# A change to a kernel

A Trainium2 kernel in Tile for eight cores. Each change is traced through the code before it is run; then its result is given, and at the end why.

## The inputs

From the reference program:

~~~python
D_MODEL = 1024
BATCH = 1
SEQ = 1024
DEPTH = 1
CTX_LEN = 256
GRID_W = 64
POOL_WIDTH = D_MODEL
POOL_GROUPS = 4
POOL_GROUP_DIM = POOL_WIDTH // POOL_GROUPS
POOL_WINDOWS = (2, 4, 8, 16)
N_HEADS = 16
QK_NOPE = 128
QK_ROPE = 64
V_DIM = 128
Q_LORA = 256
KV_LORA = 128
MLA_WIDTH = N_HEADS * V_DIM
ROPE_THETA = 10000.0
Q_BLOCK = 128
NORM_EPS = 1e-6
IN_SPLITS = (POOL_WIDTH, POOL_WIDTH, Q_LORA, KV_LORA + QK_ROPE, MLA_WIDTH, D_MODEL, D_MODEL)
IN_WIDTH = sum(IN_SPLITS)
kernel_name = "hybrid_pool_mla_prefix_dit_block"
_drawn_inputs = setup_float32
def setup_float32(seed: int = 0) -> dict:
    key = jax.random.key(0)
    ks = jax.random.split(key, 20)
    f32 = jnp.float32
    n = lambda k, shape, s: jax.random.normal(k, shape, f32) * s
    return {
        "x": n(ks[0], (BATCH, SEQ, D_MODEL), 1.0),
        "c": n(ks[1], (BATCH, D_MODEL), 1.0),
        "ctx": n(ks[2], (BATCH, CTX_LEN, D_MODEL), 1.0),
        "c_ctx": n(ks[3], (D_MODEL,), 1.0),
        "ada_w": n(ks[4], (DEPTH, D_MODEL, 3 * D_MODEL), D_MODEL ** -0.5),
        "ada_b": n(ks[5], (DEPTH, 3 * D_MODEL), 0.02),
        "norm_g": 1.0 + n(ks[6], (DEPTH, D_MODEL), 0.05),
        "w_in": n(ks[7], (DEPTH, D_MODEL, IN_WIDTH), D_MODEL ** -0.5),
        "b_gate": n(ks[8], (DEPTH, 2 * D_MODEL), 0.02),
        "w_pool": n(ks[9], (DEPTH, POOL_GROUPS, POOL_GROUP_DIM, POOL_GROUP_DIM), POOL_GROUP_DIM ** -0.5),
        "pool_scale": 1.0 + n(ks[10], (DEPTH, POOL_WIDTH), 0.1),
        "q_norm_g": 1.0 + n(ks[11], (DEPTH, Q_LORA), 0.05),
        "w_qb": n(ks[12], (DEPTH, Q_LORA, N_HEADS * (QK_NOPE + QK_ROPE)), Q_LORA ** -0.5),
        "kv_norm_g": 1.0 + n(ks[13], (DEPTH, KV_LORA), 0.05),
        "w_kvb": n(ks[14], (DEPTH, KV_LORA, N_HEADS * (QK_NOPE + V_DIM)), KV_LORA ** -0.5),
        "w_proj_pool": n(ks[15], (DEPTH, POOL_WIDTH, D_MODEL), POOL_WIDTH ** -0.5),
        "w_proj_mla": n(ks[16], (DEPTH, MLA_WIDTH, D_MODEL), MLA_WIDTH ** -0.5),
        "w_out": n(ks[17], (DEPTH, D_MODEL, D_MODEL), D_MODEL ** -0.5),
        "final_g": 1.0 + n(ks[18], (D_MODEL,), 0.05),
    }
def setup_float32(seed=0):
    import zlib
    import numpy as np
    out = dict(_drawn_inputs(seed))
    spreads = {}
    factors = {'ctx': 8.0,
     'ada_b': 4.093,
     'norm_g': 2.679,
     'b_gate': 8.0,
     'q_norm_g': 8.0,
     'kv_norm_g': 8.0}
    for name, (base, spread) in spreads.items():
        noise = np.random.default_rng([zlib.crc32(name.encode()), seed]).standard_normal(out[name].shape)
        drawn = base * np.exp(spread * noise) if base else spread * noise
        out[name] = __import__('jax').numpy.asarray(drawn.astype(out[name].dtype))
    for name, factor in factors.items():
        out[name] = (out[name] * factor).astype(out[name].dtype)
    return out
def setup_inputs():
    return {k: jnp.asarray(v).astype(jnp.bfloat16) for k, v in setup_float32(0).items()}
~~~

## The kernel

This version passes the check below. Parts that the changes do not touch are left out, as marked.

~~~python
import contextlib
import numpy as np
from concourse import mybir
import concourse.bass as bass
from concourse.libnrt import PhysicalAddress
from concourse.masks import make_identity
from concourse.replica_groups import get_dma_mask_from_physical, logical_to_physical_core_id
F32 = mybir.dt.float32
BF = mybir.dt.bfloat16
F16 = mybir.dt.float16
AF = mybir.ActivationFunctionType
ALU = mybir.AluOpType
AX = mybir.AxisListType
GROUPS = [list(range(8))]
SYNC = (mybir.DependencyClass.Sync, mybir.DependencyReason.DATA)
def input_shard_spec():
    cores = ("core_a", "core_b", "hbm")
    return {
        "ctx": (None, cores, None),
        "ada_w": (None, None, cores),
        "ada_b": (None, cores),
    }
def _tables():
    grid_w, half = 64, 32
    t_row = np.repeat(np.arange(16, dtype=np.float32), grid_w)
    t_col = np.tile(np.arange(grid_w, dtype=np.float32), 16)
# ... lines 27 to 32 left out
    kt = np.concatenate([cos, sin * sgn], axis=1).astype(np.float32)
# ... lines 34 to 55 left out
def kernel(tc, ins, outs):
    with contextlib.ExitStack() as es:
        E = mybir.EngineType
        es.enter_context(tc.manual_schedule(engines={E.PE, E.DVE, E.Activation, E.SP, E.Pool}))
        _body(tc, ins, outs, es)
def _body(tc, ins, outs, es):
# ... lines 62 to 64 left out
    w_in = ins["w_in"][0].rearrange("(k p) c -> p k c", p=128)
# ... lines 66 to 73 left out
    def s_tile(shape, dt, name):
        return ps0.tile(shape, dt, name=name, tag="s")
    vec = sb.tile([16, 128], BF, name="vec")
    vec1 = sb.tile([11, 128], BF, name="vec1")
    vec2 = sb.tile([11, 128], BF, name="vec2")
    def rows(ap):
        return ap.rearrange("(k p) -> k p", p=128)
    nc.sync.dma_start(out=vec[0:8, :], in_=rows(ins["c"][0]))
    nc.scalar.dma_start(out=vec[8:16, :], in_=rows(ins["c_ctx"]))
    ada = wp.tile([128, 8, 384], BF, name="ada", tag="wch")
# ... lines 84 to 86 left out
    xh = sb.tile([48, 1024], BF, name="xh")
    nc.scalar.dma_start(out=xh[0:32, :], in_=ins["ctx"][0])
    pid = nc.sync.partition_id()
    xo = sb.tile([128, 1024], BF, name="xo")
# ... lines 91 to 94 left out
    wqkv = wp.tile([128, 8, 448], BF, name="wqkv", tag="wch")
    nc.sync.dma_start(out=wqkv[:, 0:4, :], in_=w_in[:, 0:4, 2048:2496])
    ones_b = sb.tile([128, 512], BF, name="ones_b")
    nc.vector.memset(ones_b[:], 1.0)
    def po_alloc(shape, dt, name):
        return psr.tile(shape, dt, name=name, tag="po")
    def sm_alloc(shape, dt, name):
        return psr.tile(shape, dt, name=name, tag="sm")
    def dummies(n, w=512):
        pdm = psr.tile([128, 512], F32, name="pdm", tag="f")
        for _ in range(n):
            nc.tensor.matmul(pdm[:, 0:w], lhsT=ones_b[:, 0:128], rhs=ones_b[:, 0:w], start=True, stop=True, skip_group_check=True)
    dummies(4)
    idb = sb.tile([128, 128], BF, name="idb")
    make_identity(nc, idb[:])
    mhalf = sb.tile([128, 4], F32, name="mhalf")
    nc.gpsimd.memset(mhalf[:], -0.5)
    warm = sb.tile([128, 1], F32, name="warm")
# ... lines 113 to 115 left out
    idh = sb.tile([128, 128], F16, name="idh")
    nc.vector.tensor_copy(idh[:], idb[:])
    st = sb.tile([128, 8], F32, name="st")
    nc.vector.memset(st[:], 1.0)
    s3 = sb.tile([128, 4], F32, name="s3")
    nc.vector.memset(s3[:], 1.0)
    ones_h = sb.tile([128, 128], F16, name="ones_h")
# ... lines 123 to 126 left out
    qrp = sb.tile([128, 16, 128], F16, name="qrp")
    cka = sb.tile([128, 10, 129], F16, name="cka")
    nc.gpsimd.memset(qrp[:], 0.0)
    nc.gpsimd.memset(cka[:, :, 128:129], 1.0)
    def rsqrt(dst, src, eps=1e-6):
        nc.gpsimd.tensor_scalar(src, src, eps, None, ALU.add)
        nc.gpsimd.tensor_tensor(dst, src, mhalf[:, 0:1], ALU.pow)
    pv = s_tile([128, 16], BF, "pv")
    nc.tensor.transpose(pv[:], vec[:], idb[0:16, 0:16])
    vc = sb.tile([128, 16], F32, name="vc")
    nc.vector.tensor_copy(vc[:], pv[:])
    th = sb.tile([128, 16], F32, name="th")
    nc.scalar.activation(th[:], vc[:], AF.Tanh, scale=0.5)
    nc.vector.tensor_scalar(th[:], th[:], 0.5, 0.5, ALU.mult, ALU.add)
    sc = sb.tile([128, 2, 8], F16, name="sc")
# ... lines 142 to 145 left out
    vc1 = sb.tile([128, 11], F32, name="vc1")
# ... lines 147 to 154 left out
    adm = sb.tile([128, 3, 2], F32, name="adm")
    adm_i = nc.vector.tensor_tensor(adm[:], pa[:], vc1[:, 8:11].unsqueeze(2).to_broadcast([128, 3, 2]), ALU.add)
    pv2 = s_tile([128, 11], BF, "pv2")
    nc.tensor.transpose(pv2[:], vec2[:], idb[0:11, 0:11])
    vc2 = sb.tile([128, 11], F32, name="vc2")
    ps_half = sb.tile([128, 8], F32, name="ps_half")
    junk = sb.tile([128, 1024], BF, name="junk")
    junk2 = sb.tile([48, 1024], BF, name="junk2")
    nc.scalar.activation(junk[:], xo[:], AF.Square, scale=1.0 / 32, accum_out=st[:, 0:1])
    adg = sb.tile([128, 8, 6], F32, name="adg")
# ... lines 165 to 172 left out
    dgx = sb.tile([128, 128], F16, name="dgx")
    nc.vector.tensor_scalar(dgx[:], idh[:], st[:, 2:3], None, ALU.mult)
    dgh = sb.tile([48, 48], F16, name="dgh")
    nc.vector.tensor_scalar(dgh[:], idh[0:48, 0:48], st[0:48, 3:4], None, ALU.mult)
    nc.vector.tensor_copy(vc2[:], pv2[:])
    nc.vector.tensor_scalar(ps_half[:], vc2[:, 3:11], 0.5, None, ALU.mult)
    pxo = []
    for ks in ((0, 1, 2), (3, 4, 5, 6), (7,)):
        t = s_tile([128, len(ks), 128], F32, "pxo") if len(ks) > 1 else psr.tile([128, 1, 128], F32, name="pxo7", tag="sm")
        for n, k in enumerate(ks):
            nc.tensor.matmul(t[:, n, :], lhsT=xo[:, k * 128:(k + 1) * 128], rhs=dgx[:], start=True, stop=True)
            pxo.append(t[:, n, :])
    pxh = s_tile([128, 8, 48], F32, "pxh")
    for k in range(8):
        nc.tensor.matmul(pxh[:, k, :], lhsT=xh[:, k * 128:(k + 1) * 128], rhs=dgh[:], start=True, stop=True)
    def held(dma, src):
        tc.add_manual_dep(dma.ins, src.ins.name, mybir.DependencyInfo(*SYNC), reason="exchange goes first")
    held(nc.sync.dma_start(out=wqkv[:, 4:8, :], in_=w_in[:, 4:8, 2048:2496]), adm_i)
    tab = sb.tile([128, 1040], F16, name="tab")
    nc.sync.dma_start(out=tab[:], in_=d_tab[bass.ds(pid, 1)].rearrange("r p t -> (r p) t"))
    wqbt, wkvt = [], []
    for g in range(4):
        t = sb.tile([128, 2, 768], BF, name=f"wqb{g}")
        wqbt.append(t)
        t = sb.tile([128, 1024], BF, name=f"wkv{g}")
        wkvt.append(t)
    def load_g(g):
        d1 = nc.sync.dma_start(out=wqbt[g][:], in_=w_qb[:, :, g * 768:(g + 1) * 768])
        d2 = nc.sync.dma_start(out=wkvt[g][:], in_=ins["w_kvb"][0][:, g * 1024:(g + 1) * 1024])
        return [d1, d2]
    load_g(0)
    load_g(1)
    W = {}
    def load_w(nm, col, k0, dst=None, after=None, ah=0):
        t = dst if dst is not None else wp.tile([128, 8, 512], BF, name="wch", tag="wch")
        src = ins[nm][0].rearrange("(k p) c -> p k c", p=128)[:, k0:k0 + 8, col:col + 512]
        for hh in range(2):
            d = nc.sync.dma_start(out=t[:, hh * 4:(hh + 1) * 4, :], in_=src[:, hh * 4:(hh + 1) * 4, :])
            if after is not None and hh == ah:
                held(d, after)
        W[(nm, col, k0)] = t
    qan = sb.tile([128, 256], F16, name="qan")
    qaT = sb.tile([128, 2, 128], F16, name="qaT")
    qnT = sb.tile([128, 16, 128], F16, name="qnT", tag="A")
    qtT = sb.tile([128, 16, 128], F16, name="qtT")
    wkT = sb.tile([128, 16, 128], BF, name="wkT", tag="G")
    wqr = sb.tile([128, 2, 16, 64], BF, name="wqr", tag="B")
    qraw = sb.tile([128, 8, 128], F16, name="qraw", tag="D")
    rtmp = sb.tile([128, 8, 128], F16, name="rtmp", tag="E")
    ctmp = sb.tile([128, 8, 128], F16, name="ctmp", tag="F")
    bg = sb.tile([16, 128], BF, name="bg")
    bgT = sb.tile([128, 16], F32, name="bgT")
    fg = sb.tile([1, 1024], BF, name="fg")
    rot_t = tab[:, 384:512]
    nc.sync.dma_start(out=bg[:], in_=ins["b_gate"].rearrange("a (k p) -> (a k) p", p=128))
    nc.sync.dma_start(out=fg[:], in_=ins["final_g"].rearrange("(a d) -> a d", a=1))
    def q0(g):
        hs = slice(g * 4, g * 4 + 4)
        for k in range(2):
            nc.gpsimd.tensor_copy(wqr[:, k, hs], wqbt[g][:, k, :].rearrange("p (h c) -> p h c", c=192)[:, :, 128:192])
    def qA(g, alloc, copy):
        pw = alloc([128, 4, 128], BF, "pw")
        for j in range(4):
            nc.tensor.transpose(pw[:, j, :], wkvt[g][:, j * 256:j * 256 + 128], idb[:])
        copy(wkT[:, g * 4:g * 4 + 4, :], pw[:])
    scratch, scratch_rd = [], []
    def qB(g, alloc, copy, js=range(4)):
        pn = alloc([128, len(js), 128], F32, "pn")
        for n, j in enumerate(js):
            for k in range(2):
                m = nc.tensor.matmul(pn[:, n, :], lhsT=wqbt[g][:, k, j * 192:j * 192 + 128], rhs=qaT[:, k, :],
                                 start=(k == 0), stop=(k == 1))
                scratch.append(m.ins)
        scratch_rd.append(copy(qnT[:, g * 4 + js[0]:g * 4 + js[-1] + 1, :], pn[:]))
    def qC(g, alloc, copy, js=range(2)):
        pr = alloc([128, len(js), 128], F32, "pr")
        for n, j in enumerate(js):
            for k in range(2):
                m = nc.tensor.matmul(pr[:, n, :], lhsT=wqr[:, k, g * 4 + 2 * j:g * 4 + 2 * j + 2, :].rearrange("p a c -> p (a c)"),
                                 rhs=qaT[:, k, :], start=(k == 0), stop=(k == 1))
                scratch.append(m.ins)
        scratch_rd.append(copy(qraw[:, g * 2 + js[0]:g * 2 + js[-1] + 1, :], pr[:]))
    def qD(g, alloc, copy, js=range(4)):
        pt = alloc([128, len(js), 128], F32, "pt")
        for n, j in enumerate(js):
            h = g * 4 + j
            nc.tensor.matmul(pt[:, n, :], lhsT=wkT[:, h, :], rhs=qnT[:, h, :], start=True, stop=True)
        copy(qtT[:, g * 4 + js[0]:g * 4 + js[-1] + 1, :], pt[:])
    def qE(g, alloc, act, js=range(2)):
        n = len(js)
        gs = slice(g * 2 + js[0], g * 2 + js[-1] + 1)
        prr = alloc([128, n, 128], F32, "prr")
        nc.tensor.matmul(prr[:], lhsT=rot_t, rhs=qraw[:, gs, :], start=True, stop=True)
        cosb = tab[:, 128:256].unsqueeze(1).to_broadcast([128, n, 128])
        sinb = tab[:, 256:384].unsqueeze(1).to_broadcast([128, n, 128])
        eng = nc.gpsimd if act else nc.vector
        eng.tensor_tensor(ctmp[:, gs, :], qraw[:, gs, :], cosb, ALU.mult)
        if act:
            nc.scalar.copy(rtmp[:, gs, :], prr[:])
            eng.tensor_tensor(rtmp[:, gs, :], rtmp[:, gs, :], sinb, ALU.mult)
        else:
            eng.tensor_tensor(rtmp[:, gs, :], prr[:], sinb, ALU.mult)
        qv = qrp[:].rearrange("p (a two) t -> p a two t", two=2)
        eng.tensor_tensor(qv[0:64, gs, 0, :], ctmp[0:64, gs, :], rtmp[0:64, gs, :], ALU.add)
        eng.tensor_tensor(qv[64:128, gs, 1, :], ctmp[64:128, gs, :], rtmp[64:128, gs, :], ALU.add)
    kall = sb.tile([128, 8, 320], F16, name="kall")
    with tc.collective(replica_groups=GROUPS, shared_outs=[kall[:]], sems=1) as cc:
        AB = sb.tile([128, 2, 8, 2], F32, name="AB")
# ... lines 281 to 284 left out
        for hf in range(2):
            Dg = a1.tile([128, 4, 128], F16, name=f"Dg{hf}")
# ... lines 287 to 289 left out
        hx = sb.tile([128, 8, 176], F16, name="hx")
# ... lines 291 to 294 left out
        tmpc = sb.tile([128, 8, 48], F32, name="tmpc")
# ... lines 296 to 300 left out
        for n, k in enumerate((0, 3, 1, 4, 2, 5, 6, 7)):
            nc.tensor.matmul(pq[:], lhsT=hx[:, k, 8:136], rhs=wqkv[:, k, 256:448], start=(n == 0), stop=(n == 7))
        pc = s_tile([32, 192], F32, "pc")
        for k in range(8):
            nc.tensor.matmul(pc[:], lhsT=hx[:, k, 144:176], rhs=wqkv[:, k, 256:448], start=(k == 0), stop=(k == 7))
        pqq = s_tile([128, 256], F32, "pqq")
        def pqq_mm(ks):
            for k in ks:
                nc.tensor.matmul(pqq[:], lhsT=hx[:, k, 8:136], rhs=wqkv[:, k, 0:256], start=(k == 0), stop=(k == 7))
        pqq_mm(range(5))
        pay = sb.tile([128, 256], F16, name="pay")
        payc = sb.tile([32, 256], F16, name="payc")
        krr = sb.tile([128, 64], F32, name="krr")
        r3 = sb.tile([128, 3], F32, name="r3")
        nc.scalar.activation(junk[:, 0:128], pq[:, 0:128], AF.Square, scale=128 ** -0.5, accum_out=s3[:, 0:1])
        nc.vector.tensor_copy(krr[:], pq[:, 128:192])
        t1 = sb.tile([128, 64], F32, name="t1")
        t2 = sb.tile([128, 64], F32, name="t2")
# ... lines 319 to 328 left out
        rsqrt(r3[:, 1:2], s3[:, 1:2])
        q0(0)
        nc.vector.tensor_copy(pay[:, 192:256], pay[:, 128:192])
        nc.scalar.copy(payc[:, 0:192], pc[:])
        nc.scalar.copy(payc[:, 192:256], payc[:, 128:192])
        dgk = sb.tile([128, 128], F16, name="dgk")
        nc.vector.tensor_scalar(dgk[:], idh[:], r3[:, 0:1], None, ALU.mult)
        dgc = sb.tile([32, 32], F16, name="dgc")
        nc.vector.tensor_scalar(dgc[:], idh[0:32, 0:32], r3[0:32, 1:2], None, ALU.mult)
        ppr = s_tile([128, 160], F32, "ppr")
        ppt = s_tile([128, 160], F32, "ppt")
        nc.tensor.matmul(ppr[:, 0:128], lhsT=pay[:, 128:256], rhs=idh[:], start=True, stop=True)
        nc.tensor.matmul(ppr[:, 128:160], lhsT=payc[:, 128:256], rhs=idh[0:32, 0:32], start=True, stop=True)
        nc.tensor.matmul(ppt[:, 0:128], lhsT=pay[:, 0:128], rhs=dgk[:], start=True, stop=True)
        nc.tensor.matmul(ppt[:, 128:160], lhsT=payc[:, 0:128], rhs=dgc[:], start=True, stop=True)
        pqq_mm(range(5, 8))
        mine = sb.tile([128, 2, 160], F16, name="mine")
        nc.scalar.copy(mine[:, 1, :], ppr[:])
        mine_i = nc.vector.tensor_scalar(mine[:, 0, :], ppt[:], vc2[:, 2:3], None, ALU.mult)
        load_w("w_in", 2496, 0, after=mine_i, ah=1)
        inc = cc.remote_dma_broadcast_einops(kall[:], mine[:].rearrange("p a t -> p (a t)"),
                                             remote_sem=cc.sems[0], repeat="R p f -> S p R f")
        nc.scalar.activation(junk[:, 0:256], pqq[:], AF.Square, scale=1.0 / 16, accum_out=s3[:, 2:3])
        nc.scalar.copy(qan[:], pqq[:])
        rsqrt(r3[:, 2:3], s3[:, 2:3])
        q0(1)
        gbc = sb.tile([128, 1024], F32, name="gbc")
        for hf in range(2):
            pgb = psr.tile([128, 512], F32, name="pgb", tag=("po", "sm")[hf])
            nc.tensor.matmul(pgb[:], lhsT=ones_h[:], rhs=Dgs[hf][:].rearrange("p a b -> p (a b)"), start=True, stop=True)
            nc.scalar.copy(gbc[:, hf * 512:(hf + 1) * 512], pgb[:])
        qA(0, s_tile, nc.vector.tensor_copy)
        late_wk = []
        qA(1, s_tile, lambda o, i: late_wk.append((o, i)))
        dgq = sb.tile([128, 128], F16, name="dgq")
        nc.vector.tensor_scalar(dgq[:], idh[:], r3[:, 2:3], None, ALU.mult)
        g0 = psr.tile([128, 4, 128], F32, name="pg", tag="f")
        def gate0(k, js=range(4)):
            for j in js:
                nc.tensor.matmul(g0[:, j, :], lhsT=W[("w_in", 2496, 0)][:, k, j * 128:(j + 1) * 128], rhs=hx[:, k, 8:136],
                                 start=(k == 0 and j == 0), stop=False, skip_group_check=True)
        pqa = s_tile([128, 2, 128], F32, "pqa")
        for j in range(2):
            nc.tensor.matmul(pqa[:, j, :], lhsT=qan[:, j * 128:(j + 1) * 128], rhs=dgq[:], start=True, stop=True)
        for j in range(2):
            nc.vector.tensor_scalar(qaT[:, j, :], pqa[:, j, :], vc2[:, j:j + 1], None, ALU.mult)
        for o, i in late_wk:
            nc.vector.tensor_copy(o, i)
        gate0(0)
        gate0(1)
        qB(0, s_tile, nc.scalar.copy, (0, 1))
        qC(0, s_tile, nc.vector.tensor_copy, (0,))
        gate0(2, (0, 1))
        qD(0, s_tile, nc.scalar.copy, (0, 1))
        qE(0, s_tile, False, (0,))
        qB(0, po_alloc, nc.scalar.copy, (2, 3))
        qC(0, sm_alloc, nc.vector.tensor_copy, (1,))
        gate0(2, (2, 3))
        gate0(3)
        cc.wait_inc(cc.sems[0], inc, acquire=[kall[:]])
    mb = tab[:, 1024:1040].unsqueeze(1).to_broadcast([128, 8, 16])
    nc.gpsimd.tensor_tensor(tmpc[:, :, 32:48], tmpc[:, :, 32:48], AB[:, 1, :, 0:1].to_broadcast([128, 8, 16]), ALU.add)
    nc.gpsimd.tensor_tensor(hx[:, :, 0:8], tmpc[:, :, 32:40], mb[:, :, 0:8], ALU.mult)
    nc.gpsimd.tensor_tensor(hx[:, :, 136:144], tmpc[:, :, 40:48], mb[:, :, 8:16], ALU.mult)
    load_w("w_in", 3008, 0)
    load_g(2)
    load_w("w_in", 0, 0)
    load_g(3)
    load_w("w_in", 512, 0)
    load_w("w_in", 3520, 0)
    load_w("w_in", 1024, 0)
    wpool = sb.tile([128, 4, 2, 256], BF, name="wpool")
    nc.sync.dma_start(out=wpool[:], in_=ins["w_pool"][0].rearrange("g (k p) d -> p g k d", p=128))
    load_w("w_in", 1536, 0)
    wo = [sb.tile([128, 8, 512], BF, name=f"wo{i}") for i in range(2)]
    for i in range(2):
        load_w("w_out", 512 * i, 0, dst=wo[i])
    load_w("w_in", 4032, 0)
    for i in range(4):
        load_w("w_in", 4544 + 512 * i, 0)
    for i in range(2):
        load_w("w_proj_pool", 512 * i, 0)
    for k0 in range(2):
        for i in range(2):
            load_w("w_proj_mla", 512 * i, 8 * k0)
    kcx = sb.tile([128, 2, 2, 128], F16, name="kcx")
    kal4 = kall[:].rearrange("p r (a t) -> p a r t", a=2)
    for a in range(2):
        nc.scalar.copy(kcx[:, a].rearrange("p b t -> p (b t)").rearrange("p (r t) -> p r t", t=32),
                       kal4[:, a, :, 128:160])
    def key(a, kt):
        return kall[:, kt, a * 160:a * 160 + 128] if kt < 8 else kcx[:, a, kt - 8, :]
    es0.close()
    psS = es.enter_context(tc.psum_pool(name="psS", bufs=1, reuse_waits="tile"))
    S = psS.tile([128, 2, 10, 128], F32, name="S")
    Sbank = S[:].rearrange("p a k q -> p (a k q)")
    zT = sb.tile([128, 16, 128], BF, name="zT")
    gm2 = sb.tile([128, 16, 128], BF, name="gm2")
    gp2 = sb.tile([128, 8, 128], BF, name="gp2")
    H = {}
    s0_ins = []
    def scores(h, after4=None):
        for kt in (range(10) if h % 2 == 0 else (2, 3, 4, 5, 6, 7, 8, 9, 0, 1)):
            shared = (kt >= 8) if h % 2 == 0 else (kt < 2)
            if after4 is not None and kt == 4 - 2 * (1 - h % 2):
                after4()
            for a, q in enumerate((qtT, qrp)):
                m = nc.tensor.matmul(S[:, h % 2, kt, :], lhsT=key(a, kt), rhs=q[:, h, :], start=(a == 0), stop=(a == 1), skip_group_check=True)
                if h == 0:
                    s0_ins.append(m.ins)
                else:
                    for n in (("dsub1",) if shared else ("dmax", "dsub0", "dsub1")):
                        tc.declare_no_dep(m.ins, H[h - 1][n].ins, reason="other banks")
    def d_max(h):
        mx = at.tile([128, 128], BF, name="mx", tag="mx")
        d = nc.vector.tensor_reduce(mx[:], S[:, h % 2].rearrange("p k q -> p q k"), axis=AX.X, op=ALU.max)
        H[h] = dict(mx=mx, dmax=d)
        return d
    def p_maxT(h):
        pm = psr.tile([128, 128], BF, name="pm", tag="sm")
        nc.tensor.transpose(pm[:], H[h]["mx"][:], idb[:])
        H[h]["pm"] = pm
    def d_maxT(h):
        pm = H[h]["pm"]
        nm = at.tile([128, 1], F32, name="nm", tag="nm")
        nc.vector.reduce_max(nm[:], pm[:], axis=AX.X)
        D = at.tile([128, 128], BF, name="D", tag="D")
        nc.vector.tensor_scalar(D[:], idb[:], nm[:], None, ALU.mult)
        H[h]["D"] = D
    def p_bcast(h):
        pb = psr.tile([128, 128], F32, name="pb", tag="sm")
        nc.tensor.matmul(pb[:], lhsT=ones_b[:, 0:128], rhs=H[h]["D"][:], start=True, stop=True)
        mbc = at.tile([128, 128], F32, name="mbc", tag="mbc")
        nc.scalar.copy(mbc[:], pb[:])
        H[h]["pb"] = mbc
    def d_sub(h):
        sx = at.tile([128, 10, 128], F32, name="sx", tag="sx")
        parts = (slice(8, 10), slice(0, 8)) if h % 2 == 0 else (slice(0, 2), slice(2, 10))
        for n, b in enumerate(parts):
            nb = b.stop - b.start
            d = nc.vector.tensor_tensor(sx[:, b, :], S[:, h % 2, b, :], H[h]["pb"][:].unsqueeze(1).to_broadcast([128, nb, 128]), ALU.subtract)
            H[h][f"dsub{n}"] = d
            if h == 15:
                for m in pm_ins:
                    tc.declare_no_dep(d.ins, m.ins, reason="other banks")
        H[h]["sx"] = sx
    def a_exp(h):
        P = at.tile([128, 10, 128], BF, name="P", tag="P")
        nc.scalar.activation(P[:], H[h]["sx"][:], AF.Exp, scale=192 ** -0.5)
        H[h]["P"] = P
    def p_pv(h):
        po = psr.tile([128, 129], F32, name="po", tag="po")
        for kt in range(10):
            nc.tensor.matmul(po[:], lhsT=H[h]["P"][:, kt, :], rhs=cka[:, kt, :], start=(kt == 0), stop=(kt == 9))
        H[h]["po"] = po
    def d_rcp(h):
        ri = at.tile([128, 1], F32, name="ri", tag="ri")
        nc.vector.reciprocal(ri[:], H[h]["po"][:, 128:129])
        H[h]["ri"] = ri
    def a_oc(h):
        ri = H[h]["ri"]
        oc = at.tile([128, 128], F16, name="oc", tag="oc")
        nc.scalar.activation(oc[:], H[h]["po"][:, 0:128], AF.Copy, scale=ri[:])
        H[h]["oc"] = oc
    def p_oT(h):
        poT = psr.tile([128, 128], F16, name="poT", tag="po")
        nc.tensor.transpose(poT[:], H[h]["oc"][:], idh[:])
        H[h]["poT"] = poT
    def a_oT(h):
        poT = H[h]["poT"]
        ocT = at.tile([128, 128], F16, name="ocT", tag="ocT")
        nc.scalar.copy(ocT[:], poT[:])
        H[h]["ocT"] = ocT
    def p_wv(h):
        pz = psr.tile([128, 128], F32, name="pz", tag="po")
        g, j = h // 4, h % 4
        nc.tensor.matmul(pz[:], lhsT=wkvt[g][:, j * 256 + 128:j * 256 + 256], rhs=H[h]["ocT"][:], start=True, stop=True)
        H[h]["pz"] = pz
    def d_z(h):
        nc.vector.scalar_tensor_tensor(zT[:, h, :], H[h]["pz"][:], 0.5, gm2[:, h, :], ALU.mult, ALU.mult)
    def f_alloc(shape, dt, name):
        return psr.tile(shape, dt, name=name, tag="f")
    def f_gate(dst, base, g, part=None):
        w = W[("w_in", base, 0)]
        box = {} if part is None else {"p": part}
        def mm(j, k):
            def go():
                if not box:
                    box["p"] = f_alloc([128, 4, 128], F32, "pg")
                nc.tensor.matmul(box["p"][:, j, :], lhsT=w[:, k, j * 128:(j + 1) * 128], rhs=hx[:, k, 8:136],
                                 start=(k == 0), stop=(k == 7), skip_group_check=part is not None)
            return go
        def evac():
            tg = at.tile([128, 4, 128], F16, name="tg", tag="tg")
            xg = at.tile([128, 4, 128], F16, name="xg", tag="xg")
            nc.scalar.activation(tg[:], box["p"][:], AF.Tanh, scale=0.5)
            nc.scalar.copy(xg[:], box["p"][:])
            nc.gpsimd.tensor_tensor(tg[:], tg[:], xg[:], ALU.mult)
            if dst is gp2:
                nc.gpsimd.tensor_tensor(tg[:], tg[:], xg[:], ALU.add)
                nc.gpsimd.tensor_tensor(dst[:, g * 4:(g + 1) * 4, :], tg[:],
                                        ps_half[:, g * 4:(g + 1) * 4].unsqueeze(2).to_broadcast([128, 4, 128]), ALU.mult)
            else:
                nc.gpsimd.tensor_tensor(dst[:, g * 4:(g + 1) * 4, :], tg[:], xg[:], ALU.add)
        if part is not None:
            return [mm(j, k) for k in range(4, 8) for j in range(4)], evac
        return [mm(j, k) for j in range(4) for k in range(8)], evac
    uT = sb.tile([128, 8, 144], F32, name="uT")
    dT = sb.tile([128, 8, 128], F16, name="dT")
    zpT = sb.tile([128, 8, 128], BF, name="zpT")
    def pool_part(g):
        src = uT[:, 2 * g:2 * g + 2, :]
        width = 144
        for lv in range(g + 1):
            step = 1 << lv
            dst = a1.tile([128, 2, 144], F32, name=f"pl{lv % 2}", tag=f"pl{lv % 2}")
            width -= step
            nc.gpsimd.tensor_tensor(dst[:, :, 0:width], src[:, :, 0:width], src[:, :, step:step + width], ALU.add)
            src = dst
        o = 8 - (1 << g)
        m = a1.tile([128, 2, 128], F32, name="plm", tag="plm")
        cb = tab[:, 512 + g * 128:640 + g * 128].unsqueeze(1).to_broadcast([128, 2, 128])
        nc.gpsimd.tensor_tensor(m[:], src[:, :, o:o + 128], cb, ALU.mult)
        nc.gpsimd.tensor_tensor(dT[:, 2 * g:2 * g + 2, :], m[:], uT[:, 2 * g:2 * g + 2, 8:136], ALU.subtract)
    def f_u(tiles):
        box = {}
        def mm(n, ct, k):
            def go():
                if not box:
                    box["p"] = f_alloc([128, len(tiles), 144], F32, "pu")
                w = W[("w_in", 512 * (ct // 4), 0)]
                c0 = (ct % 4) * 128
                nc.tensor.matmul(box["p"][:, n, :], lhsT=w[:, k, c0:c0 + 128], rhs=hx[:, k, 0:144],
                                 start=(k == 0), stop=(k == 7))
            return go
        def evac():
            nc.scalar.copy(uT[:, tiles[0]:tiles[-1] + 1, :], box["p"][:])
            for g in range(4):
                if 2 * g + 1 in tiles:
                    pool_part(g)
        return [mm(n, ct, k) for n, ct in enumerate(tiles) for k in range(8)], evac
    def f_pool(hf):
        box = {}
        def mm(j, k):
            def go():
                if not box:
                    box["p"] = psr.tile([128, 4, 128], F32, name="pp", tag="sm")
                g, e = (hf * 4 + j) // 2, j % 2
                nc.tensor.matmul(box["p"][:, j, :], lhsT=wpool[:, g, k, e * 128:(e + 1) * 128], rhs=dT[:, 2 * g + k, :],
                                 start=(k == 0), stop=(k == 1))
            return go
        def evac():
            tp = a1.tile([128, 4, 128], F32, name="tp", tag="tp")
            nc.scalar.copy(tp[:], box["p"][:])
            nc.gpsimd.tensor_tensor(zpT[:, hf * 4:hf * 4 + 4, :], tp[:], gp2[:, hf * 4:hf * 4 + 4, :], ALU.mult)
        return [mm(j, k) for j in range(4) for k in range(2)], evac
    late = {}
    def lazy(name, shape, dt, tag):
        if name not in late:
            late[name] = sb.tile(shape, dt, name=name, tag=tag)
        return late[name]
    def f_m(i):
        w = W[("w_in", 4544 + 512 * i, 0)]
        box = {}
        def mm(j, k):
            def go():
                if not box:
                    box["p"] = f_alloc([128, 4, 128], F32, "pmg")
                nc.tensor.matmul(box["p"][:, j, :], lhsT=w[:, k, j * 128:(j + 1) * 128], rhs=hx[:, k, 8:136], start=(k == 0), stop=(k == 7))
            return go
        def evac():
            thm = lazy("thm", [128, 4, 512], F16, "A")
            for j in range(4):
                nc.scalar.activation(thm[:, i, j * 128:(j + 1) * 128], box["p"][:, j, :], AF.Tanh, scale=0.5, bias=bgT[:, i * 4 + j:i * 4 + j + 1])
        return [mm(j, k) for j in range(4) for k in range(8)], evac
    def f_pp(i):
        w = W[("w_proj_pool", 512 * i, 0)]
        box = {}
        def mm(j, k):
            def go():
                if not box:
                    box["p"] = f_alloc([128, 4, 128], F32, "py")
                nc.tensor.matmul(box["p"][:, j, :], lhsT=w[:, k, j * 128:(j + 1) * 128], rhs=zpT[:, k, :], start=(k == 0), stop=(k == 7))
            return go
        def evac():
            mgp = lazy("mgp", [128, 2, 512], BF, "B")
            yp = a1.tile([128, 512], F32, name="yp", tag="tp")
            yt = a1.tile([128, 512], F32, name="yt", tag="yt")
            nc.scalar.copy(yp[:], box["p"][:].rearrange("p a t -> p (a t)"))
            nc.gpsimd.tensor_tensor(yt[:], late["thm"][:, i, :], yp[:], ALU.mult)
            nc.gpsimd.tensor_tensor(mgp[:, i, :], yt[:], yp[:], ALU.add)
        return [mm(j, k) for j in range(4) for k in range(8)], evac
    fgb = sb.tile([128, 1024], BF, name="fgb")
    def f_fg(hf):
        box = {}
        def go():
            box["p"] = sm_alloc([128, 512], F32, "pfg")
            nc.tensor.matmul(box["p"][:], lhsT=ones_b[0:1, 0:128], rhs=fg[:, hf * 512:(hf + 1) * 512], start=True, stop=True)
        def evac():
            nc.scalar.copy(fgb[:, hf * 512:(hf + 1) * 512], box["p"][:])
        return [go], evac
    def qp(fn, g, *a, alloc=sm_alloc):
        return [lambda: fn(g, alloc, *a)], None
    CP = nc.scalar.copy
    fillers = {
        0: [f_gate(gm2, 2496, 0, g0)],
        1: [f_gate(gm2, 3008, 1), qp(qD, 1, CP)],
        2: [f_u([0, 1, 2]), qp(qA, 2, CP)],
        3: [f_u([3, 4, 5]), qp(qB, 2, CP)],
        4: [f_u([6, 7]), qp(qC, 2, CP)],
        5: [f_gate(gm2, 3520, 2), qp(qE, 2, True)],
        6: [f_gate(gp2, 1024, 0), qp(qA, 3, CP)],
        7: [f_gate(gp2, 1536, 1), qp(qB, 3, CP)],
        8: [f_gate(gm2, 4032, 3), qp(qC, 3, CP)],
        9: [f_m(0), qp(qD, 3, CP)],
        10: [f_m(1), qp(qE, 3, True)],
        11: [f_m(2), f_pool(0)],
        12: [f_m(3), f_pool(1)],
# ... lines 647 to 649 left out
    def fgroup(s, i):
        fs = fillers.get(s, [])
        if i == 0:
            return fs[0] if fs else ([], None)
        return [f for x in fs[1:] for f in x[0]], [x[1] for x in fs[1:] if x[1] is not None]
    pm_ins = []
    def pm_mm(hs, js=range(8)):
        for h in hs:
            for j in js:
                w = W[("w_proj_mla", 512 * (j // 4), 8 * (h // 8))]
                m = nc.tensor.matmul(Sbank[:, j * 128:(j + 1) * 128], lhsT=w[:, h % 8, (j % 4) * 128:(j % 4 + 1) * 128],
                                     rhs=zT[:, h, :], start=(h == 0 and j % 4 == 0), stop=(h == 15), skip_group_check=True)
                pm_ins.append(m)
                for d in ("dmax", "dsub0", "dsub1"):
                    if d in H.get(15, {}):
                        tc.declare_no_dep(m.ins, H[15][d].ins, reason="other banks")
    def keys_rows(g, alloc):
        pk = alloc([128, 5, 128], F16, "pk")
        for j in range(5):
            nc.tensor.transpose(pk[:, j, :], key(0, g * 5 + j), idh[:])
        nc.scalar.copy(cka[:, g * 5:(g + 1) * 5, 0:128], pk[:])
    def s_scratch(b):
        return lambda shape, dt, name: Sbank[:, b * 512:b * 512 + shape[1] * 128].rearrange("p (j t) -> p j t", t=128)
    pend = None
    for s in range(0, 16):
        def early():
            if s >= 2:
                p_oT(s - 2)
                a_oT(s - 2)
            if s == 2:
                qE(1, sm_alloc, True)
            if s == 5:
                qD(2, sm_alloc, CP)
        scores(s, early)
        if s == 0:
            del scratch[:], scratch_rd[:]
            qB(1, s_scratch(3), CP)
            qC(1, s_scratch(4), CP)
            rb, rc = (r.ins for r in scratch_rd)
            for m in scratch[8:] + s0_ins:
                tc.declare_no_dep(rb, m, reason="other banks")
            for m in scratch[:8] + s0_ins:
                tc.declare_no_dep(rc, m, reason="other banks")
            for m in scratch[8:]:
                tc.declare_no_dep(m, rb, reason="other banks")
            qE(0, po_alloc, True, (1,))
            qD(0, sm_alloc, CP, (2, 3))
            keys_rows(0, po_alloc)
        mm0, ev0 = fgroup(s, 0)
        mm1, ev1 = fgroup(s, 1)
        if 2 <= s:
            p_wv(s - 2)
        if pend is not None:
            pend()
        if s == 1:
            keys_rows(1, po_alloc)
            for f in mm1:
                f()
            mm1 = []
        if 1 <= s:
            a_exp(s - 1)
        for f in mm1:
            f()
        for e in ev1:
            e()
        na = 8 if s == 0 else 26 - 2 * len(mm1) if s < 2 else 26 - max(1, len(mm1))
        na = min(na, len(mm0) * 3 // 4)
        na = min(na, 22)
        nb = min(na + 3, len(mm0))
        for f in mm0[:na]:
            f()
        if s == 15:
            pm_mm((0, 1))
        if s == 1:
            pbg = psr.tile([128, 16], BF, name="pbg", tag="po")
            nc.tensor.transpose(pbg[:], bg[:], idb[0:16, 0:16])
        d = d_max(s)
        if s == 0:
            for m in scratch + [rb, rc]:
                tc.declare_no_dep(d.ins, m, reason="other banks")
        if s == 1:
            nc.vector.tensor_scalar(bgT[:], pbg[:], 0.5, None, ALU.mult)
        if s == 15:
            for m in pm_ins:
                tc.declare_no_dep(d.ins, m.ins, reason="other banks")
        if 2 <= s:
            d_z(s - 2)
        p_maxT(s)
        d_maxT(s)
        for f in mm0[na:nb]:
            f()
        if 1 <= s:
            p_pv(s - 1)
            d_rcp(s - 1)
        p_bcast(s)
        if 1 <= s:
            a_oc(s - 1)
        for f in mm0[nb:]:
            f()
        d_sub(s)
        if s == 15:
            pm_mm((2,))
# ... lines 752 to 754 left out
        if s == 5:
            q0(3)
        if s == 1:
            q0(2)
        if s in (9, 10, 11, 12):
            i, kk = (s - 9) // 2, ((s - 9) % 2) * 4
# ... lines 761 to 763 left out
    fall = [wp.tile([128, 8, 512], BF, name="fall", tag="wch") for _ in range(2)]
# ... lines 765 to 779 left out
    mgT = sb.tile([128, 8, 128], BF, name="mgT", tag="E")
    mgf = mgT[:].rearrange("p a t -> p (a t)")
    thm, mgp = late["thm"], late["mgp"]
    sf = sb.tile([128, 5], F32, name="sf")
    pieces = [(0, 512), (512, 768), (768, 1024)]
    py2 = [psr.tile([128, c1 - c0], F32, name="pw2", tag=t) for (c0, c1), t in zip(pieces, ("po", "f", "sm"))]
    reads = []
    def merge(q):
        sl = slice((q % 2) * 256, (q % 2) * 256 + 256)
        tm = at.tile([128, 256], BF, name="tm", tag="tm")
        reads.append(nc.vector.scalar_tensor_tensor(tm[:], thm[:, 2 + q // 2, sl], 1.0, Sbank[:, q * 256:(q + 1) * 256], ALU.add, ALU.mult))
        nc.vector.tensor_tensor(mgf[:, q * 256:(q + 1) * 256], tm[:], mgp[:, q // 2, sl], ALU.add)
# ... lines 792 to 803 left out
    def wo_mm(n, ks):
        c0, c1 = pieces[n]
        for k in ks:
            nc.tensor.matmul(py2[n][:], lhsT=mgT[:, k, :], rhs=wo[c0 // 512][:, k, c0 % 512:c0 % 512 + c1 - c0], start=False, stop=(k == 7))
# ... lines 808 to 812 left out
    yf = sb.tile([128, 1024], F32, name="yf")
    fin = sb.tile([128, 1024], BF, name="fin", tag="F")
# ... lines 815 to 822 left out
    dst = [fall[c0 // 512][:, :, c0 % 512:c0 % 512 + c1 - c0] for c0, c1 in cols]
    with tc.collective(replica_groups=GROUPS, shared_outs=[f[:] for f in fall], sems=4) as cc:
# ... lines 825 to 829 left out
        for arm in tc.SwitchCoreId([mybir.EngineType.Pool], n=128):
# ... lines 831 to 839 left out
            else:
                cc.wait_entry_barrier(synchronizes=[f[:] for f in fall])
                for n in range(4):
                    cc.wait_inc(cc.sems[n], sum(bin(m).count("1") for m in masks), acquire=[dst[n]])
    ov = out[0].rearrange("(r p) d -> p r d", p=128)
    with tc.If(pid == 0):
# ... lines 846 to 849 left out
~~~

## The check

Each version is built for the chip and then run in the instruction-level simulator with its race detector on. The run must end, and the outputs must be finite and agree with the reference within bounds. A version can fail by a data race, a semaphore race, a deadlock, NaN or inf, wrong values, a read of memory that it has not written, or a refusal by the build. The simulator fills memory that was never written with NaN and refuses most reads of bytes that still belong to an earlier tile. Tile gives a tile its slot at its first write; tiles of one tag take their slots in the order in which the code first writes them, while other ready work may be reordered; a deadlock over slots is found when the kernel is built.

## Change 1, to the kernel above

~~~diff
--- before.py
+++ after.py
@@ -196,12 +196,12 @@
         wqbt.append(t)
         t = sb.tile([128, 1024], BF, name=f"wkv{g}")
         wkvt.append(t)
-    def load_g(g):
+    def load_g(g, after=None):
         d1 = nc.sync.dma_start(out=wqbt[g][:], in_=w_qb[:, :, g * 768:(g + 1) * 768])
         d2 = nc.sync.dma_start(out=wkvt[g][:], in_=ins["w_kvb"][0][:, g * 1024:(g + 1) * 1024])
-        return [d1, d2]
+        if after is not None:
+            held(d1, after)
     load_g(0)
-    load_g(1)
     W = {}
     def load_w(nm, col, k0, dst=None, after=None, ah=0):
         t = dst if dst is not None else wp.tile([128, 8, 512], BF, name="wch", tag="wch")
@@ -211,6 +211,7 @@
             if after is not None and hh == ah:
                 held(d, after)
         W[(nm, col, k0)] = t
+    load_w("w_in", 2496, 0)
     qan = sb.tile([128, 256], F16, name="qan")
     qaT = sb.tile([128, 2, 128], F16, name="qaT")
     qnT = sb.tile([128, 16, 128], F16, name="qnT", tag="A")
@@ -345,35 +346,29 @@
         mine = sb.tile([128, 2, 160], F16, name="mine")
         nc.scalar.copy(mine[:, 1, :], ppr[:])
         mine_i = nc.vector.tensor_scalar(mine[:, 0, :], ppt[:], vc2[:, 2:3], None, ALU.mult)
-        load_w("w_in", 2496, 0, after=mine_i, ah=1)
         inc = cc.remote_dma_broadcast_einops(kall[:], mine[:].rearrange("p a t -> p (a t)"),
                                              remote_sem=cc.sems[0], repeat="R p f -> S p R f")
         nc.scalar.activation(junk[:, 0:256], pqq[:], AF.Square, scale=1.0 / 16, accum_out=s3[:, 2:3])
         nc.scalar.copy(qan[:], pqq[:])
         rsqrt(r3[:, 2:3], s3[:, 2:3])
-        q0(1)
         gbc = sb.tile([128, 1024], F32, name="gbc")
         for hf in range(2):
             pgb = psr.tile([128, 512], F32, name="pgb", tag=("po", "sm")[hf])
             nc.tensor.matmul(pgb[:], lhsT=ones_h[:], rhs=Dgs[hf][:].rearrange("p a b -> p (a b)"), start=True, stop=True)
             nc.scalar.copy(gbc[:, hf * 512:(hf + 1) * 512], pgb[:])
         qA(0, s_tile, nc.vector.tensor_copy)
-        late_wk = []
-        qA(1, s_tile, lambda o, i: late_wk.append((o, i)))
         dgq = sb.tile([128, 128], F16, name="dgq")
         nc.vector.tensor_scalar(dgq[:], idh[:], r3[:, 2:3], None, ALU.mult)
         g0 = psr.tile([128, 4, 128], F32, name="pg", tag="f")
         def gate0(k, js=range(4)):
             for j in js:
                 nc.tensor.matmul(g0[:, j, :], lhsT=W[("w_in", 2496, 0)][:, k, j * 128:(j + 1) * 128], rhs=hx[:, k, 8:136],
-                                 start=(k == 0 and j == 0), stop=False, skip_group_check=True)
+                                 start=(k == 0 and j == 0), stop=(k == 7), skip_group_check=True)
         pqa = s_tile([128, 2, 128], F32, "pqa")
         for j in range(2):
             nc.tensor.matmul(pqa[:, j, :], lhsT=qan[:, j * 128:(j + 1) * 128], rhs=dgq[:], start=True, stop=True)
         for j in range(2):
             nc.vector.tensor_scalar(qaT[:, j, :], pqa[:, j, :], vc2[:, j:j + 1], None, ALU.mult)
-        for o, i in late_wk:
-            nc.vector.tensor_copy(o, i)
         gate0(0)
         gate0(1)
         qB(0, s_tile, nc.scalar.copy, (0, 1))
@@ -384,12 +379,15 @@
         qB(0, po_alloc, nc.scalar.copy, (2, 3))
         qC(0, sm_alloc, nc.vector.tensor_copy, (1,))
         gate0(2, (2, 3))
-        gate0(3)
+        for k in range(3, 8):
+            gate0(k)
         cc.wait_inc(cc.sems[0], inc, acquire=[kall[:]])
+    q0(1)
     mb = tab[:, 1024:1040].unsqueeze(1).to_broadcast([128, 8, 16])
     nc.gpsimd.tensor_tensor(tmpc[:, :, 32:48], tmpc[:, :, 32:48], AB[:, 1, :, 0:1].to_broadcast([128, 8, 16]), ALU.add)
     nc.gpsimd.tensor_tensor(hx[:, :, 0:8], tmpc[:, :, 32:40], mb[:, :, 0:8], ALU.mult)
     nc.gpsimd.tensor_tensor(hx[:, :, 136:144], tmpc[:, :, 40:48], mb[:, :, 8:16], ALU.mult)
+    load_g(1, mine_i)
     load_w("w_in", 3008, 0)
     load_g(2)
     load_w("w_in", 0, 0)
@@ -426,9 +424,9 @@
     gm2 = sb.tile([128, 16, 128], BF, name="gm2")
     gp2 = sb.tile([128, 8, 128], BF, name="gp2")
     H = {}
-    s0_ins = []
-    def scores(h, after4=None):
-        for kt in (range(10) if h % 2 == 0 else (2, 3, 4, 5, 6, 7, 8, 9, 0, 1)):
+    s0_ins, s1_ins = [], []
+    def scores(h, after4=None, kts=None):
+        for kt in kts or (range(10) if h % 2 == 0 else (2, 3, 4, 5, 6, 7, 8, 9, 0, 1)):
             shared = (kt >= 8) if h % 2 == 0 else (kt < 2)
             if after4 is not None and kt == 4 - 2 * (1 - h % 2):
                 after4()
@@ -437,8 +435,11 @@
                 if h == 0:
                     s0_ins.append(m.ins)
                 else:
+                    if kts:
+                        s1_ins.append(m.ins)
                     for n in (("dsub1",) if shared else ("dmax", "dsub0", "dsub1")):
-                        tc.declare_no_dep(m.ins, H[h - 1][n].ins, reason="other banks")
+                        if n in H[h - 1]:
+                            tc.declare_no_dep(m.ins, H[h - 1][n].ins, reason="other banks")
     def d_max(h):
         mx = at.tile([128, 128], BF, name="mx", tag="mx")
         d = nc.vector.tensor_reduce(mx[:], S[:, h % 2].rearrange("p k q -> p q k"), axis=AX.X, op=ALU.max)
@@ -471,6 +472,9 @@
             if h == 15:
                 for m in pm_ins:
                     tc.declare_no_dep(d.ins, m.ins, reason="other banks")
+            if h == 0:
+                for m in s1_ins + scratch + [r.ins for r in scratch_rd]:
+                    tc.declare_no_dep(d.ins, m, reason="other banks")
         H[h]["sx"] = sx
     def a_exp(h):
         P = at.tile([128, 10, 128], BF, name="P", tag="P")
@@ -508,7 +512,7 @@
         nc.vector.scalar_tensor_tensor(zT[:, h, :], H[h]["pz"][:], 0.5, gm2[:, h, :], ALU.mult, ALU.mult)
     def f_alloc(shape, dt, name):
         return psr.tile(shape, dt, name=name, tag="f")
-    def f_gate(dst, base, g, part=None):
+    def f_gate(dst, base, g, part=None, kouter=False):
         w = W[("w_in", base, 0)]
         box = {} if part is None else {"p": part}
         def mm(j, k):
@@ -516,7 +520,7 @@
                 if not box:
                     box["p"] = f_alloc([128, 4, 128], F32, "pg")
                 nc.tensor.matmul(box["p"][:, j, :], lhsT=w[:, k, j * 128:(j + 1) * 128], rhs=hx[:, k, 8:136],
-                                 start=(k == 0), stop=(k == 7), skip_group_check=part is not None)
+                                 start=(k == 0 and (j == 0 or not kouter)), stop=(k == 7), skip_group_check=kouter)
             return go
         def evac():
             tg = at.tile([128, 4, 128], F16, name="tg", tag="tg")
@@ -531,7 +535,9 @@
             else:
                 nc.gpsimd.tensor_tensor(dst[:, g * 4:(g + 1) * 4, :], tg[:], xg[:], ALU.add)
         if part is not None:
-            return [mm(j, k) for k in range(4, 8) for j in range(4)], evac
+            return [], evac
+        if kouter:
+            return [mm(j, k) for k in range(8) for j in range(4)], evac
         return [mm(j, k) for j in range(4) for k in range(8)], evac
     uT = sb.tile([128, 8, 144], F32, name="uT")
     dT = sb.tile([128, 8, 128], F16, name="dT")
@@ -632,7 +638,7 @@
     CP = nc.scalar.copy
     fillers = {
         0: [f_gate(gm2, 2496, 0, g0)],
-        1: [f_gate(gm2, 3008, 1), qp(qD, 1, CP)],
+        1: [f_gate(gm2, 3008, 1, None, True), qp(qD, 1, CP)],
         2: [f_u([0, 1, 2]), qp(qA, 2, CP)],
         3: [f_u([3, 4, 5]), qp(qB, 2, CP)],
         4: [f_u([6, 7]), qp(qC, 2, CP)],
@@ -670,8 +676,40 @@
         nc.scalar.copy(cka[:, g * 5:(g + 1) * 5, 0:128], pk[:])
     def s_scratch(b):
         return lambda shape, dt, name: Sbank[:, b * 512:b * 512 + shape[1] * 128].rearrange("p (j t) -> p j t", t=128)
+    scores(0)
+    fillers[0][0][1]()
+    dm0 = d_max(0)
+    del scratch[:], scratch_rd[:]
+    qB(1, s_scratch(3), CP)
+    qC(1, s_scratch(4), CP)
+    rb, rc = (r.ins for r in scratch_rd)
+    for m in scratch:
+        tc.declare_no_dep(m, dm0.ins, reason="other banks")
+    for r in (rb, rc):
+        for m in s0_ins + [dm0.ins]:
+            tc.declare_no_dep(r, m, reason="other banks")
+    for m in scratch[8:]:
+        tc.declare_no_dep(rb, m, reason="other banks")
+        tc.declare_no_dep(m, rb, reason="other banks")
+    for m in scratch[:8]:
+        tc.declare_no_dep(rc, m, reason="other banks")
+    qE(0, po_alloc, True, (1,))
+    qD(0, sm_alloc, CP, (2, 3))
+    keys_rows(0, po_alloc)
+    scores(1, None, (2, 3, 4))
+    p_maxT(0)
+    d_maxT(0)
+    scores(1, None, (5, 6, 7, 8, 9))
+    mm1st, ev1st = fillers[1][0]
+    for f in mm1st[:4]:
+        f()
+    p_bcast(0)
+    for f in mm1st[4:8]:
+        f()
+    fillers[1][0] = (mm1st[8:], ev1st)
+    d_sub(0)
     pend = None
-    for s in range(0, 16):
+    for s in range(1, 16):
         def early():
             if s >= 2:
                 p_oT(s - 2)
@@ -680,21 +718,7 @@
                 qE(1, sm_alloc, True)
             if s == 5:
                 qD(2, sm_alloc, CP)
-        scores(s, early)
-        if s == 0:
-            del scratch[:], scratch_rd[:]
-            qB(1, s_scratch(3), CP)
-            qC(1, s_scratch(4), CP)
-            rb, rc = (r.ins for r in scratch_rd)
-            for m in scratch[8:] + s0_ins:
-                tc.declare_no_dep(rb, m, reason="other banks")
-            for m in scratch[:8] + s0_ins:
-                tc.declare_no_dep(rc, m, reason="other banks")
-            for m in scratch[8:]:
-                tc.declare_no_dep(m, rb, reason="other banks")
-            qE(0, po_alloc, True, (1,))
-            qD(0, sm_alloc, CP, (2, 3))
-            keys_rows(0, po_alloc)
+        scores(s, early, (0, 1) if s == 1 else None)
         mm0, ev0 = fgroup(s, 0)
         mm1, ev1 = fgroup(s, 1)
         if 2 <= s:
@@ -712,7 +736,7 @@
             f()
         for e in ev1:
             e()
-        na = 8 if s == 0 else 26 - 2 * len(mm1) if s < 2 else 26 - max(1, len(mm1))
+        na = 26 - max(1, len(mm1))
         na = min(na, len(mm0) * 3 // 4)
         na = min(na, 22)
         nb = min(na + 3, len(mm0))
@@ -724,9 +748,6 @@
             pbg = psr.tile([128, 16], BF, name="pbg", tag="po")
             nc.tensor.transpose(pbg[:], bg[:], idb[0:16, 0:16])
         d = d_max(s)
-        if s == 0:
-            for m in scratch + [rb, rc]:
-                tc.declare_no_dep(d.ins, m, reason="other banks")
         if s == 1:
             nc.vector.tensor_scalar(bgT[:], pbg[:], 0.5, None, ALU.mult)
         if s == 15:
~~~

### Trace

1. The hunks in the order of the diff.
 - `load_g` gains `after`. The call `load_g(1)` after `load_g(0)` is removed. This touches tiles `wqb1` and `wkv1`.
 - `load_w("w_in", 2496, 0)` moves from the exchange block to just after the definition of `load_w`, without a hold (tag `wch`).
 - Inside the collective, `q0(1)`, `qA(1, ...)`, `late_wk` and its copy loop are removed. `gate0` gets `stop=(k == 7)`.
 - `gate0(3)` becomes k = 3..7 (PSUM tag `f`). `q0(1)` is put after the `with` block, and `load_g(1, mine_i)` after the halo operations.
 - `scores` gains `kts` and `s1_ins`. `d_sub(0)` drops dependences on scratch and scores of head 1 (tile `S`).
 - `f_gate` gains `kouter`; with `part` it returns no matmuls. Filler 1 uses `kouter`.
 - Head 0 is peeled out of the loop, and the loop starts at s = 1. The `na` formula loses its s = 0 and s = 1 cases.

2. The load of 2496. The `wch` tiles were first written in the order `ada`, `wqkv`, 2496, 3008. They still are, because the new call stands after both `wqkv` DMAs. `held` is defined before it, and `after=None` needs no instruction. The readers are `gate0(k)` through `W[("w_in", 2496, 0)]`, all later. This hunk holds.

3. Does the new `gate0` form complete the sums? The calls are k = 0, 1, 2 with j in (0, 1), 2 with j in (2, 3), and then 3 to 7. That is 8 values of k times 4 values of j, or 32 matmuls. `start` is true only at k = 0, j = 0. The tile is 4·128·4 = 2048 bytes, one bank. By the PSUM page of the Trainium skill, the first flag clears the written bits of the bank, and later matmuls overwrite where a bit is clear and add where it is set. So j = 1..3 at k = 0 overwrite and k = 1..7 add. The old 16 + 16 split is replaced by 32 + 0, and `return [], evac` matches it.

4. Who writes `wqb1` before its readers now? The definition loop `for g in range(4)` only calls `sb.tile` and writes nothing. The only writer of these tiles in the printed code is
 `d1 = nc.sync.dma_start(out=wqbt[g][:], in_=w_qb[:, :, g * 768:(g + 1) * 768])`
 inside `load_g(g)`. Before the change, `load_g(1)` stood right after `load_g(0)`, well ahead of `q0(1)`. After it, the text order is: `cc.wait_inc(...)`, end of block, `q0(1)`, `mb = ...`, three `nc.gpsimd.tensor_tensor` lines, `load_g(1, mine_i)`.

5. Running `q0(1)` by hand: `hs = slice(4, 8)`. For k = 0 it issues `nc.gpsimd.tensor_copy(wqr[:, 0, 4:8], wqbt[1][:, 0, :]...[:, :, 128:192])`, and k = 1 does the same. These are Python calls that run at once, not a deferred lambda, so their reads are traced before the write from `load_g(1, mine_i)`. Could the DMA be ordered first by a dependence? Dependences follow the traced order: a read traced before a write makes the write wait for the read. The DMA can therefore only come after these copies. The `mine_i` hold cannot bring it forward.

6. Does `wqb1` have any content by then? Tile assigns its slot at the first write, and no write has been traced, so the two copies read a tile with neither a slot nor data. No left-out region between the removed call and the new one needs to be guessed at: the loads of groups 0, 2 and 3 are all printed, and the unchanged left-out lines lived beside an early `load_g(1)` and had no need to write `wqb1`. This is a read of memory that was never written, on every schedule.

7. What follows if the read were let through? `wqr[:, :, 4:8]` would hold NaN or old bytes. `qC(1, s_scratch(4), CP)` uses them as `lhsT` and copies the product to `qraw`, which goes on through `qE(1)` to `qrp` and the scores of heads 4 to 7. That would be NaN later, behind the read itself.

8. The removed `qA(1, ...)`: who now writes `wkT[:, 4:8, :]`? The printed calls are `qA(0, s_tile, ...)`, `qp(qA, 2, CP)` at s = 2 and `qp(qA, 3, CP)` at s = 6. None is for group 1; neither the peeled head nor the loop adds one. The reader remains: `qp(qD, 1, CP)` in filler 1, whose matmuls take `lhsT=wkT[:, h, :]` for h = 4..7. Lines 647 to 649 continue the fillers past key 12, too late for s = 1. So there is a second read of unwritten bytes, this time in a tile that does have a slot. It comes later than step 5 in the program.

9. The peeled head on PSUM. Each head of `S` is 10·128·4 = 5120 bytes. Head 0 takes banks 0, 1 and the first half of 2; head 1 takes the second half of bank 2, then 3 and 4. `scores(1, None, (2, 3, 4))` begins at column 12·128 = 1536, the start of bank 3. `dm0` reads banks 0 to 2, so dropping that edge is sound. The scratch of `qB(1)` fills bank 3, and `qC(1)` takes the first 256 columns of bank 4. The edges from head 1's scores to `rb` and `rc` are not dropped, so the scratch is read out first. `d_sub(0)` touches banks 0 to 2 only, and its dropped edges name banks 3 and 4.

10. `scores(1, early, (0, 1))` writes bank 2. It drops only `dsub1`, which for h = 0 reads kt 0..7 in banks 0 and 1, and keeps `dmax` and `dsub0`. `if n in H[h - 1]` covers the early calls, where `dsub0` does not exist yet. No conflict arises.

11. `kouter` in filler 1: `mm1st[:4]` is k = 0 with j = 0..3, and `start` is set only at j = 0, the pattern of step 3. `fillers[1][0] = (mm1st[8:], ev1st)` leaves 24; at s = 1 `na` = min(25, 18, 22) = 18 and `nb` = 21, so all 24 are issued. The tag `f` tile follows the evacuation of `g0`, called as `fillers[0][0][1]()`.

12. Ranking. The copies in `q0(1)` before `load_g(1, mine_i)` are met first and are certain on every schedule. The missing `qA(1)` is a second certain fault of the same kind. The forecast is a failure at the read of `wqbt[1]`, before any value comparison; should the read pass, NaN would be the symptom.

Verdict before the run: it reads memory that it has not written, or goes out of bounds (chance of passing: 2 in 100).

### Result

The version read memory that it had not written, or went out of bounds.

~~~text
concourse.bass_interp.WorkerFailure: Worker process crashed during simulation: 1 (exit code 1), 5 (exit code 1), 6 (exit code 1), 8 (exit code 1)
Worker 1 raised RuntimeError: Attempt to read data for sbuf tensor wqb1_269 (id: 38) accessed memory that's uninitialized
(The other workers' errors are in this exception's `raised`, and on stderr.)
~~~

## Trying a fix

Steps 4 to 6 found this fault: the message names `wqb1`, which `q0(1)` reads before `load_g(1, mine_i)` writes it. The held load must come first. Step 8's missing writer of `wkT` heads 4 to 7 needs `qA(1)` before `qD(1)`; filler 1 holds that reader.

~~~diff
--- before.py
+++ after.py
@@ -383,4 +383,5 @@
             gate0(k)
         cc.wait_inc(cc.sems[0], inc, acquire=[kall[:]])
+    load_g(1, mine_i)
     q0(1)
     mb = tab[:, 1024:1040].unsqueeze(1).to_broadcast([128, 8, 16])
@@ -388,5 +389,4 @@
     nc.gpsimd.tensor_tensor(hx[:, :, 0:8], tmpc[:, :, 32:40], mb[:, :, 0:8], ALU.mult)
     nc.gpsimd.tensor_tensor(hx[:, :, 136:144], tmpc[:, :, 40:48], mb[:, :, 8:16], ALU.mult)
-    load_g(1, mine_i)
     load_w("w_in", 3008, 0)
     load_g(2)
@@ -639,5 +639,5 @@
     fillers = {
         0: [f_gate(gm2, 2496, 0, g0)],
-        1: [f_gate(gm2, 3008, 1, None, True), qp(qD, 1, CP)],
+        1: [f_gate(gm2, 3008, 1, None, True), qp(qA, 1, CP), qp(qD, 1, CP)],
         2: [f_u([0, 1, 2]), qp(qA, 2, CP)],
         3: [f_u([3, 4, 5]), qp(qB, 2, CP)],
~~~

Both group 1 tiles are now written before `q0(1)`, `qB(1)` and the new `qA(1)`, and `wkT[:, 4:8, :]` is written before `qD(1)`. The new `pw` takes 1024 bytes under tag `sm`, after `pb` has been copied out and before `pt`. `mm1` is emptied at s = 1, so `na` stays 18. The remaining risk is in the dropped edges of the peeled head, which the first fault hid; steps 9 and 10 found them sound. Chance of passing: 82 in 100.

The patched version passed the check.

The pass confirms that group 1 is loaded before it is read and that the second missing writer is supplied; the patched version was not run on a chip. No hunk was tested alone. The patch cures both faults and keeps the hold on `mine_i`.

## Why change 1 failed

The rule that decides is in the section on the check: memory must be written before it is read. Accesses are tracked in the order written, so a DMA that stands after the copies can only wait for them and never feed them.

In the passing kernel, `q0(1)` was protected by `load_g(1)` directly after `load_g(0)`, far ahead of it, and `qD(1)` by the `qA(1, ...)` and `late_wk` copies inside the collective.

A chip would be harmed (not run): by the code, `wqr` for heads 4 to 7 would take leftover bytes, and `qC(1)` would carry them into those heads' scores.

The trace in hindsight. The forecast of the trace was right, and steps 4 to 6 decided it. In step 6 the phrase "reads a tile with neither a slot nor data" is false. The build succeeded and the simulator names the tile with an id, so the tile had a location; only the data was missing. Step 6 also leans on left-out lines having "no need to write `wqb1`"; the message settles that. Step 8's second fault was never met alone: the first read stopped the failing version, and the patched version has `qp(qA, 1, CP)` ahead of `qp(qD, 1, CP)` in filler 1. The recounts of 2048 and 5120 bytes, column 1536, and 18 and 21 hold.

To carry over. When a change removes a writer, moves a load later or moves its consumer elsewhere, list for each part of a tile that is read its writer and its first reader in program order, and check that the writer still comes first. A tile can be written in one part and not in another, as `wkT` was. A helper call such as `q0(1)` hides the read, so expand it with its argument.
